# A change to a kernel

A Trainium2 kernel in Tile. Each change is traced through the code before it is run; then its result is given, and at the end why.

## The reference

~~~python
import numpy as np
def setup_inputs():
    batch, n_heads, seq_t, seq_s, channels = 8, 12, 512, 512, 64
    return {
        "x": np.random.randn(batch, n_heads, seq_t, channels).astype(np.float32),
        "y": np.random.randn(batch, n_heads, seq_s, channels).astype(np.float32),
    }
def reference(x: np.ndarray, y: np.ndarray) -> np.ndarray:
    return np.einsum('bhtc,bhsc->bhts', x, y).astype(np.float32)
import numpy as _np_drawn
_drawn = setup_inputs
def setup_inputs():
    _np_drawn.random.seed(105514959)
    return _drawn()
~~~

## The kernel

This version passes the check below.

~~~python
from contextlib import ExitStack
import concourse.bass as bass
import concourse.tile as tile
from concourse import bass_utils, mybir
from concourse._compat import with_exitstack
@with_exitstack
def kernel_body(
    ctx: ExitStack,
    tc: tile.TileContext,
    x: bass.AP,
    y: bass.AP,
    out: bass.AP,
):
    nc = tc.nc
    B, H, T, C = x.shape
    _, _, S, _ = y.shape
    P = 128
    G = 16
    Q = P // G
    R = T // Q
    NG = B * H // G
    NH = 2 * NG
    V = G // 4
    K = 8
    E = R // K
    D = 32
    SLOTS = 5
    N = K * S
    SINGLE = 2 * V
    SHARED = V * NH - V
    fp32 = mybir.dt.float32
    bf16 = mybir.dt.bfloat16
    u32 = mybir.dt.uint32
    COPY = mybir.ActivationFunctionType.Copy
    assert C == 2 * D and S == T and R == 2 * D and Q * V == D
    assert N == R * C and NG > 2
    xf, yf, of = (a.rearrange("b h t c -> (b h t c)") for a in (x, y, out))
    xv, yv = (a.rearrange("(g p n) -> g p n", p=P, n=N) for a in (xf, yf))
    ov = of.rearrange("(o u h q n) -> o h q u n", u=2, h=V, q=Q * E, n=N)
    ow = of.rearrange("(o a j q n) -> o j q a n", a=4, j=2, q=Q * E, n=N)
    def buffer(name, width, dtype):
        return nc.alloc_sbuf_tensor(name, [P, width], dtype)[:, :]
    pairs = [buffer(f"pair{i}", 2 * N, fp32) for i in range(3)]
    slots = [p[:, j * N:(j + 1) * N] for p in pairs for j in range(2)]
    extra = slots[SLOTS]
    xks = [
        extra[:, :N // 2].bitcast(bf16) if i == 1 else buffer(f"xk{i}", R * C, bf16)
        for i in range(NG - 1)
    ]
    ybs = [
        [
            extra[:, (2 + h) * N // 4:(3 + h) * N // 4].bitcast(u32)
            if i == 1 else buffer(f"yb{h}{i}", R // 2 * D, u32)
            for i in range(NG - 1 + h)
        ]
        for h in range(2)
    ]
    xbs = [buffer(f"xb{half}", K * E * D, u32) for half in range(2)]
    xTs = [buffer(f"xT{i}", K * D * E, u32) for i in range(2)]
    yTs = [buffer(f"yT{i}", D * R // 2, u32) for i in range(2)]
    pms = [nc.alloc_psum_tensor(f"pm{i}", [P, 4, S], fp32)[:, :, :] for i in range(2)]
    engines = {"act": nc.scalar, "dve": nc.vector, "pool": nc.gpsimd, "pe": nc.tensor, "sp": nc.sync}
    sems, ticks, snaps, writer, readers = {}, {}, {}, {}, {}
    known, own = {e: {} for e in engines}, {e: {} for e in engines}
    def need(name, points, told=True):
        best = {}
        for p, v in points:
            if known[name].get(p, 0) < v:
                best[p] = max(best.get(p, 0), v)
        for p, v in list(best.items()):
            if any(snaps[q, w].get(p, 0) >= v for q, w in best.items() if q != p):
                del best[p]
        for p, v in best.items():
            if told:
                engines[name].wait_ge(sems[p], v)
            known[name][p] = v
            for q, w in snaps[p, v].items():
                known[name][q] = max(known[name].get(q, 0), w)
    def promise(name, reads, writes):
        points = [writer[r] for r in (*reads, *writes) if r in writer]
        points += [v for w in writes for v in readers.get(w, ())]
        if name == "pool" and name in ticks:
            points.append((name, ticks[name]))
        return points
    def record(name, p, step, reads, writes, queue=False):
        at = (p, ticks.get(p, 0) + step)
        ticks[p] = at[1]
        if not queue:
            own[name][p] = at[1]
        snaps[at] = {**known[name], **own[name], p: at[1]}
        for r in reads:
            readers.setdefault(r, []).append(at)
        for w in writes:
            writer[w], readers[w] = at, []
    def signal(p):
        if p not in sems:
            sems[p] = nc.alloc_semaphore(p)
        return sems[p]
    def emit(name, make, reads=(), writes=(), dma=None, by=None, step=1):
        need(name, promise(name, reads, writes))
        p = by or name
        if dma is not None:
            p, step = f"dma{dma}", 16
        make().then_inc(signal(p), step)
        record(name, p, step, reads, writes, dma is not None)
    loaded = {}
    places = [0, 1, 2, 3, 4, 0, 1, 2, 3, 4, 1, 3]
    alone = [0, 2, 4, 0, 1, 3, 2, 4]
    heads = [0, 2, 1, 3]
    held = [[("xk", 1)], [("yb", h, 1, ch) for h in range(2) for ch in range(2)]]
    in_front = ["dve", "pool", "dve", "act"]
    def copy(name, dst, src, reads, writes, by=None):
        emit(
            name,
            lambda: nc.scalar.activation(dst, src, COPY)
            if name == "act"
            else engines[name].tensor_copy(dst, src),
            reads,
            writes,
            by=by,
        )
    def both(*ids):
        return [("slot", i, pm) for i in ids for pm in range(2)]
    def place(ap, pattern):
        name = ap.tensor.name
        return mybir.PhysicalAccessPattern(
            ap=pattern, offset=ap.offset, dtype=ap.dtype, memref=name, memsetref=f"{name}_set"
        )
    def transfer(name, dst, src, to=None, of=None):
        to = to or dst.ap
        of = of or [src.ap[0], *[[1, 1]] * (len(to) - len(src.ap)), *src.ap[1:]]
        return engines[name].add_instruction(
            mybir.InstDMACopy(
                name=nc.get_next_instruction_name(),
                engine=engines[name].engine,
                ins=[place(src, of)],
                outs=[place(dst, to)],
                mode="Copy",
                cce_op=mybir.AluOpType.bypass,
                queue={"sp": "qSPDynamicHW", "pool": "qPoolDynamic"}[name],
            )
        )
    def load(n):
        i = loaded[n] = places[n]
        emit(
            "sp",
            lambda: nc.sync.dma_start(slots[i], (yv if n % 2 else xv)[n // 2]),
            writes=both(i),
            dma=i,
        )
    def compress(n):
        i = loaded.pop(n)
        g = n // 2
        if n % 2 == 0:
            xk = g % (NG - 1)
            copy("act", xks[xk], slots[i], both(i), [("xk", xk)])
            return
        ys = slots[i].rearrange("p (r c) -> p r c", c=C)
        for half in range(2):
            b = g % (NG - 1 + half)
            yv2 = ybs[half][b].bitcast(bf16).rearrange("p (j c w) -> p j w c", j=R // 2, w=2)
            for ch in range(2):
                copy(
                    in_front[2 * half + ch],
                    yv2[ch * 64:(ch + 1) * 64],
                    ys[half * 64:(half + 1) * 64, :, ch * D:(ch + 1) * D].rearrange(
                        "p (j w) c -> p j w c", w=2
                    ),
                    both(i),
                    [("yb", half, b, ch)],
                )
    def mix(i, name, part):
        g, half = divmod(i, 2)
        ch, u = divmod(part, 2)
        lo = half * 64 + u * D
        xk = g % (NG - 1)
        xv2 = xbs[half].bitcast(bf16).rearrange("p (k e c u) -> p k e c u", k=K, e=E, u=2)
        copy(
            name,
            xv2[part * D:(part + 1) * D, :, :, :, u],
            xks[xk].rearrange("p (e k c) -> p k e c", e=E, k=K)[lo:lo + D, :, :, ch * D:(ch + 1) * D],
            [("xk", xk)],
            [("xb", half, part)],
        )
    def transposes(i):
        g, half = divmod(i, 2)
        b = g % (NG - 1 + half)
        emit(
            "dve",
            lambda: nc.vector.transpose(
                xTs[half].rearrange("p (k r e) -> p k e r", k=K, e=E),
                xbs[half].rearrange("p (k e c) -> p k e c", k=K, e=E),
            ),
            [("xb", half, part) for part in range(4)],
            [("xT", half)],
        )
        emit(
            "dve",
            lambda: nc.vector.transpose(
                yTs[half].rearrange("p (r j) -> p j r", r=D),
                ybs[half][b].rearrange("p (j c) -> p j c", c=D),
            ),
            [("yb", half, b, ch) for ch in range(2)],
            [("yT", half)],
            by="made",
            step=V,
        )
    def products(half, h, k):
        xT = xTs[half].bitcast(bf16).rearrange("p (k h m) -> p k h m", k=K, h=V)
        yT = yTs[half].bitcast(bf16)
        for j in range(4):
            last = nc.tensor.matmul(
                pms[k // 4][:, j, :], xT[:, k + j, h, :], yT[:, h * S:(h + 1) * S],
                start=True, stop=True,
            )
        return last
    def all_products():
        for p in range(2):
            nc.tensor.nop().then_inc(signal(f"free{p}"), 1)
        with nc.Fori(1, V * NH + 1, 2 * V, engines=[nc.tensor.engine]) as first:
            for half in range(2):
                for j, h in enumerate(heads):
                    at = half * V + j
                    if j == 0:
                        nc.tensor.wait_ge(sems["made"], first + (half * V + V - 1))
                    for p in range(2):
                        nc.tensor.wait_ge(sems[f"free{p}"], first + at)
                        products(half, h, 4 * p).then_inc(signal("pe"), 1)
    def halves(o, s):
        to, mine = ov[o // V, heads[o % V]], slots[s]
        mid, step = N // 2, to.ap[0][0]
        emit("sp", lambda: nc.sync.dma_start(to[:, :, :mid], mine[:, :mid]), reads=both(s), dma=s)
        for b in range(2):
            for u in range(2):
                for p, n, k in ((32 * b, 8, 4), (32 * b + 16, 1, 1), (32 * b + 20, 6, 3), (32 * b + 64, 16, 8)):
                    dst = to[p // 2:p // 2 + n, u, mid:]
                    src = mine[p + u:p + u + 2 * n - 1:2, mid:]
                    dims = [[step * n // k, k], [step, n // k], dst.ap[-1]]
                    emit("pool", lambda: transfer("pool", dst, src, dims), reads=[("slot", s, 1)], dma="pool")
                p = 32 * b + 18 + u
                dst, src = to[p // 2:p // 2 + 1, u, mid:], mine[p:p + 1, mid:]
                four = [[mid // 4, 4], [1, mid // 4]]
                emit(
                    "sp", lambda: transfer("sp", dst, src, [dst.ap[0], *four], [src.ap[0], *four]),
                    reads=[("slot", s, 1)], dma="few",
                )
    def store(o):
        i, j = divmod(o, V)
        if o == SHARED:
            halves(o, (o - SINGLE) // 2 % 3 * 2)
        elif o == SHARED + 1:
            s = (o - SINGLE) // 2 % 3 * 2 + 1
            emit("sp", lambda: nc.sync.dma_start(ov[i, heads[j]], slots[s]), reads=both(s), dma=s)
        elif o < SINGLE:
            s = alone[o]
            emit("sp", lambda: nc.sync.dma_start(ov[i, heads[j]], slots[s]), reads=both(s), dma=s)
        elif o % 2:
            n = (o - SINGLE) // 2 % 3
            emit(
                "sp", lambda: transfer("sp", ow[i, heads[j - 1]], pairs[n]),
                reads=both(2 * n, 2 * n + 1), dma=2 * n,
            )
    def result(o):
        s = alone[o] if o < SINGLE else (o - SINGLE) // 2 % 3 * 2 + o % 2
        ot = slots[s].rearrange("p (r s) -> p r s", s=S)
        for k in range(0, K, 4):
            pm = k // 4
            half = o // V % 2
            reads, writes = [("xT", half), ("yT", half)], [("pm", pm)]
            signal("pe")
            need("pe", promise("pe", reads, writes), told=False)
            record("pe", "pe", 1, reads, writes)
            copy(
                "dve" if o == V * NH - 1 else "act", ot[:, k:k + 4, :], pms[pm],
                [("pm", pm)], [("slot", s, pm), *(held[pm] if s == SLOTS else ())], by=f"free{pm}",
            )
        store(o)
    def prepare(i):
        if i < NH:
            transposes(i)
        if i + 1 < NH:
            for part in range(4):
                mix(i + 1, "dve", part)
    with tc.tile_critical():
        for n in range(SLOTS):
            load(n)
    tc.close()
    tc.compile()
    for p in range(2):
        ticks[f"free{p}"] = 1
    for half, name in enumerate(("dve", "pool")):
        emit(
            name,
            lambda: engines[name].memset(xbs[half], 0.0),
            writes=[("xb", half, part) for part in range(4)],
        )
    for n in range(2 * NG):
        if n == 11:
            result(3)
        compress(n)
        mix(n // 4, "pool", n % 4)
        if n == 4:
            transposes(0)
        if n < 5:
            load(n + SLOTS)
        elif n in (6, 8):
            load(n // 2 + 7)
        if n > 7 and n < 11:
            result(n - 8)
        if n == 9:
            transposes(1)
    prepare(2)
    for o in range(V, V * NH):
        result(o)
        if o % V == V - 1:
            prepare(o // V + 2)
    emit("sp", nc.sync.nop)
    all_products()
    last = f"dma{(V * NH - SINGLE - 2) // 2 % 3 * 2}"
    others = [p for p in sems if p != last]
    need("pool", [(p, ticks[p]) for p in others])
    for p in others:
        nc.gpsimd.sem_clear(sems[p])
    need("pool", [(last, ticks[last])])
    nc.gpsimd.sem_clear(sems[last])
_INS = ['x', 'y']
_OUTS = [((8, 12, 512, 512), 'float32')]
def kernel(**inputs):
    import numpy as _np
    import concourse.bacc as _bacc
    import concourse.tile as _tile
    from concourse import mybir as _mybir
    from concourse.bass_utils import run_bass_kernel_spmd as _run
    nc = _bacc.Bacc("TRN2", target_bir_lowering=False, num_devices=1)
    arrays, args = {}, []
    for name in _INS:
        a = _np.ascontiguousarray(inputs[name])
        if a.dtype.kind in "iu":
            a = a.astype(_np.int64)
        arrays[f"in_{name}_dram"] = a
        args.append(nc.dram_tensor(f"in_{name}_dram", a.shape, _mybir.dt.from_np(a.dtype), kind="ExternalInput").ap())
    for i, (shape, dtype) in enumerate(_OUTS):
        dt = _mybir.dt.from_np(_np.dtype(dtype))
        args.append(nc.dram_tensor(f"out_{i}_dram", shape, dt, kind="ExternalOutput").ap())
    with _tile.TileContext(nc) as tc:
        kernel_body(tc, *args)
    r = _run(nc, [arrays], core_ids=[0])
    got = tuple(r.results[0][f"out_{i}_dram"] for i in range(len(_OUTS)))
    return got[0]
~~~

## The check

Each version is built for the chip and then run in the instruction-level simulator with its race detector on. The run must end, and the outputs must be finite and agree with the reference within bounds. A version can fail by a data race, a semaphore race, a deadlock, NaN or inf, wrong values, a read of memory that it has not written, or a refusal by the build. The simulator fills memory that was never written with NaN and refuses most reads of bytes that still belong to an earlier tile. Tile gives a tile its slot at its first write; tiles of one tag take their slots in the order in which the code first writes them, while other ready work may be reordered; a deadlock over slots is found when the kernel is built.

## Change 1, to the kernel above

~~~diff
--- before.py
+++ after.py
@@ -205,19 +205,21 @@
             by="made",
             step=V,
         )
-    def products(half, h, k):
+    def products(half, h, k, apart=False):
         xT = xTs[half].bitcast(bf16).rearrange("p (k h m) -> p k h m", k=K, h=V)
         yT = yTs[half].bitcast(bf16)
         for j in range(4):
-            last = nc.tensor.matmul(
-                pms[k // 4][:, j, :], xT[:, k + j, h, :], yT[:, h * S:(h + 1) * S],
-                start=True, stop=True,
-            )
+            for u in range(2 if apart else 1):
+                last = nc.tensor.matmul(
+                    pms[k // 4][u * 64:u * 64 + (64 if apart else P), j, :],
+                    xT[:, k + j, h, u::2 if apart else 1], yT[:, h * S:(h + 1) * S],
+                    start=True, stop=True,
+                )
         return last
     def all_products():
         for p in range(2):
             nc.tensor.nop().then_inc(signal(f"free{p}"), 1)
-        with nc.Fori(1, V * NH + 1, 2 * V, engines=[nc.tensor.engine]) as first:
+        with nc.Fori(1, V * (NH - 2) + 1, 2 * V, engines=[nc.tensor.engine]) as first:
             for half in range(2):
                 for j, h in enumerate(heads):
                     at = half * V + j
@@ -226,28 +228,45 @@
                     for p in range(2):
                         nc.tensor.wait_ge(sems[f"free{p}"], first + at)
                         products(half, h, 4 * p).then_inc(signal("pe"), 1)
-    def halves(o, s):
+        for o in range(V * (NH - 2), V * NH):
+            if o % V == 0:
+                nc.tensor.wait_ge(sems["made"], o + V)
+            for p in range(2):
+                nc.tensor.wait_ge(sems[f"free{p}"], o + 1)
+                products(o // V % 2, heads[o % V], 4 * p, o == SHARED).then_inc(signal("pe"), 1)
+    def shares(o, s):
         to, mine = ov[o // V, heads[o % V]], slots[s]
-        mid, step = N // 2, to.ap[0][0]
-        emit("sp", lambda: nc.sync.dma_start(to[:, :, :mid], mine[:, :mid]), reads=both(s), dma=s)
-        for b in range(2):
-            for u in range(2):
-                for p, n, k in ((32 * b, 8, 4), (32 * b + 16, 1, 1), (32 * b + 20, 6, 3), (32 * b + 64, 16, 8)):
-                    dst = to[p // 2:p // 2 + n, u, mid:]
-                    src = mine[p + u:p + u + 2 * n - 1:2, mid:]
-                    dims = [[step * n // k, k], [step, n // k], dst.ap[-1]]
-                    emit("pool", lambda: transfer("pool", dst, src, dims), reads=[("slot", s, 1)], dma="pool")
-                p = 32 * b + 18 + u
-                dst, src = to[p // 2:p // 2 + 1, u, mid:], mine[p:p + 1, mid:]
-                four = [[mid // 4, 4], [1, mid // 4]]
-                emit(
-                    "sp", lambda: transfer("sp", dst, src, [dst.ap[0], *four], [src.ap[0], *four]),
-                    reads=[("slot", s, 1)], dma="few",
+        for p, n, k in ((32, 32, 8), (96, 32, 8), (0, 16, 4), (16, 1, 1), (20, 12, 3), (64, 32, 8)):
+            q, u = p % 64, p // 64
+            dst, src = to[q:q + n, u], mine[p:p + n]
+            dims = [[N * n // k, k], [N, n // k], [1, N]]
+            emit("pool", lambda: transfer("pool", dst, src, dims), reads=both(s), dma="pool")
+    def again():
+        half, h = SHARED // V % 2, heads[SHARED % V]
+        xT = xTs[half].bitcast(bf16).rearrange("p (k h m) -> p k h m", k=K, h=V)
+        yT = yTs[half].bitcast(bf16)
+        for c in range(3, -1, -1):
+            for j in range(2):
+                last = nc.tensor.matmul(
+                    pms[0][:4 * c + 4, j, :], xT[:, 2 * c + j, h, 32 - 8 * c:40:2], yT[:, h * S:(h + 1) * S],
+                    start=True, stop=True,
                 )
+        return last
+    def rest():
+        half, part = SHARED // V % 2, N // 4
+        to, mine = ov[SHARED // V, heads[SHARED % V]], xks[0][:16].bitcast(fp32)[:, :part]
+        emit("pe", again, [("xT", half), ("yT", half)], [("pm", 0)])
+        copy("dve", mine.rearrange("p (r s) -> p r s", s=S), pms[0][:16, :2], [("pm", 0)], [("xk", 0)])
+        for i in range(1, 4):
+            dst, src = to[16 + i, 0], mine[i::4]
+            emit(
+                "sp", lambda: transfer("sp", dst, src, [[part, 4], [1, part]], list(src.ap)),
+                reads=[("xk", 0)], dma="few",
+            )
     def store(o):
         i, j = divmod(o, V)
         if o == SHARED:
-            halves(o, (o - SINGLE) // 2 % 3 * 2)
+            shares(o, (o - SINGLE) // 2 % 3 * 2)
         elif o == SHARED + 1:
             s = (o - SINGLE) // 2 % 3 * 2 + 1
             emit("sp", lambda: nc.sync.dma_start(ov[i, heads[j]], slots[s]), reads=both(s), dma=s)
@@ -314,8 +333,9 @@
         result(o)
         if o % V == V - 1:
             prepare(o // V + 2)
+    all_products()
+    rest()
     emit("sp", nc.sync.nop)
-    all_products()
     last = f"dma{(V * NH - SINGLE - 2) // 2 % 3 * 2}"
     others = [p for p in sems if p != last]
     need("pool", [(p, ticks[p]) for p in others])
~~~

### Trace

1. Constants: Q=8, R=64, NG=6, NH=12, V=4, K=8, N=4096, SINGLE=8, SHARED=44. The hunks:
- `products` gains `apart`: two 64-column matmuls per bank of `pms`, stationary `u::2`.
- `Fori` ends at `V * (NH - 2) + 1` = 41; outputs 40..47 are unrolled, with waits on `made`, `free0`, `free1`.
- `halves` becomes `shares`: six pool DMAs from `slots[s]` on `dmapool`.
- New `again` (8 matmuls into `pms[0]` banks 0, 1) and `rest` (DVE copy into `xks[0]`, three SP DMAs on `dmafew`).
- `store(44)` calls `shares`.
- The tail order is `all_products()`, `rest()`, SP nop.

2. Do the unrolled waits match the loop? `first` = 1, 9, 17, 25, 33 covers o = first−1+at = 0..39. The loop waited `made >= first + half*V + V - 1` = o+4 and `free >= first + at` = o+1. The tail waits `o + V` at o=40 (44) and o=44 (48), and `o + 1`. `made` reaches 12×4 = 48. Half `o // V % 2` and head `heads[o % V]` agree with `result`. Two `pe` increments per output give 96, as `result` records.

3. `products` without `apart`: u=0, partitions 0:128, columns `0::1`, the old matmul. With `apart` (o=44, half 1, h=`heads[0]`=0): `xT` has 4096 bf16 = 8×4×128, so m=128. The old store mapped partition 2q+u to `to[q, u]`. Now column 2q+u lands on partition 64u+q. Can the second `start=True` spoil the first half of the bank? The Trainium skill ("PSUM — Partial Sum Buffer") states that the flag clears bits, not data, only on the quadrants written, and that different column tiles may share a bank. u=0 writes quadrants 0–1, u=1 quadrants 2–3, both contract over all 128 rows, and nothing accumulates. The output starts at partition 0 or 64, both legal tile positions.

4. `shares`: s = 36//2 % 3 × 2 = 0. With `q, u = p % 64, p // 64`:
- (32,32,8): u=0, q 32–63; (96,32,8): u=1, q 32–63.
- (0,16,4): u=0, q 0–15; (16,1,1): u=0, q 16; (20,12,3): u=0, q 20–31.
- (64,32,8): u=1, q 0–31.

In `(o u h q n)` the q step is N. For (20,12,3) `dims` = [[4N,3],[N,4],[1,N]], twelve rows in order against twelve partitions. Left unstored: u=0, q=17, 18, 19, that is columns 34, 36, 38. These fall to `rest`.

5. Ordering of `shares`: `reads=both(s)` makes pool wait for both copies of result 44 through `free1 >= 46` (start 1, plus 45 copies), whose snapshot holds `free0` at 46. The removed SP DMA took its wait and one `dma0` increment with it; `ticks` follows the emitted code. Is slot 0 rewritten while the DMAs fly? o=45 uses slot 1, o=46 and 47 use 19 % 3 × 2 = 2 and 3. No writer follows, so `dmapool` is waited on only at its total, 96.

6. `again`, by hand, bank j, k = 2c+j:
- c=3: columns 8..38, 16 of them, partitions 0–15; partitions 12–15 hold 32, 34, 36, 38.
- c=2: columns 16..38, partitions 0–11; 8–11 hold 32..38.
- c=1: columns 24..38, partitions 0–7; 4–7 hold 32..38.
- c=0: columns 32..38, partitions 0–3.

Column counts equal `4 * c + 4` each time. Each later matmul overwrites lower partitions only and clears the bits of quadrant 0; by the page in step 3 the bytes it does not write keep their data and stay readable. The Trainium skill ("TensorE: Matmul & The Clock Gate") states that matmuls start and end in program order, so c=0 lands last and the increment on `last` covers all eight. Partition 4c+i then holds q=16+i, rows k=2c and 2c+1.

7. Values in `rest`: `xks[0]` is its own 4096-bf16 buffer, 2048 fp32 per partition, so `[:, :part]` with part=1024 fits. `pms[0][:16, :2]` is 16×2×512, matching the rearranged `mine`. `mine[i::4]` is partitions i, i+4, i+8, i+12, that is c=0..3. The destination [[1024,4],[1,1024]] from `to[16 + i, 0]` puts c at offset 1024c = rows 2c, 2c+1 of 512. i=1..3 gives q=17..19, exactly the gap of step 4, with no DRAM overlap. The partition step sits in dim 0. `place` now receives a bitcast view, with its own fp32 dtype and offset; how the builder names that view is not printed.

8. Is `again` ordered after the last read of `pms[0]`? `emit("pe", again, ..., [("pm", 0)])` gathers the writer (pe, 95) and the reader (free0, 49), the DVE copy of result 47. The untold `need` of result 47 left `known["pe"]["free0"]` at 48, so `wait_ge(free0, 49)` is emitted; (pe, 95) lies in its snapshot. 49 needs every increment. Meanwhile DVE may read `pms[1]`, four other banks. `xT`, `yT` half 1 were last written by `transposes(11)`, covered by `made >= 48`, and `prepare(12)`, `prepare(13)` emit nothing.

9. The DVE copy waits `pe >= 97`. Its write of `("xk", 0)` gathers the ACT writer for g=5 and the DVE readers `mix(10)`, `mix(11)`, all recorded under that name. Its DVE neighbour, the copy of `pms[1]`, touches other bytes; the new copy has a single PSUM input. The SP DMAs read `("xk", 0)` and wait for that `dve` tick. `dmafew` is shared by three DMAs and waited on only at 48.

10. A cycle? PE needs `free0 >= 49`, from a DVE copy needing `pe >= 95`, already issued. DVE then needs 96, then 97. SP issues the pair store of 46/47 before the `rest` DMAs and needs only `free0`, `free1`, then `dve`. Every chain points backward.

11. Clears against waits. The nop follows SP's new wait on `dve`, so `need("pool", ...)` on the `sp` tick orders that wait before `sem_clear`. PE's wait on `free0` precedes tick 97, DVE's wait on `pe` precedes its last tick, and both are among `others` or in their snapshots. `last` = dma(38//2 % 3 × 2) = `dma2`, the final pair store, unchanged. No buffer is added.

12. Weighing: the semaphore counts match, the nine DMAs tile output 44 exactly once, and no unordered access was found. The riskiest new access is `again` overwriting `pms[0]` after result 47, closed by the `free0 >= 49` wait that `emit("pe", again, ...)` produces; next is the DVE read of partitions 4–15, closed in step 6. A refusal of the strided narrow stationary operand or of the bitcast DMA source remains possible but is not shown by the code. The version should pass.

Verdict before the run: it passes the check (chance of passing: 82 in 100).

### Result

The version passed the check.

## Why change 1 passed

A near version failed with a data race:

~~~text
RaceCondition: Single-core race (core 0)
WRITE(out_0_dram) without proper synchronization with prior op WRITE(out_0_dram) that updates dmapool to 48, but this WRITE only waited on dmapool >= 0. Both are SDMA packets (numbered per (queue, engine) ring, over the whole run, in the order their producers registered them): prior is packets on SWDGE queue 0 (qPoolDynamic) engines 0,1,2,3,4,5,6,7,8,9,10,11,12,13,14,15 (#2 on engine 0); current is packets on SWDGE queue 0 (qPoolDynamic) engines 0,1,2,3,4,5,6,7,8,9,10,11,12,13,14,15 (#3 on engine 0): the two DMAs spray these bytes over their engines differently (or the simulator does not know  [cut]
[cut]
~~~

From that version to this one (the hunks that bear on the fault; one other is left out):

~~~diff
--- before.py
+++ after.py
@@ -206,17 +206,19 @@
             step=V,
         )
-    def products(half, h, k):
+    def products(half, h, k, apart=False):
         xT = xTs[half].bitcast(bf16).rearrange("p (k h m) -> p k h m", k=K, h=V)
         yT = yTs[half].bitcast(bf16)
         for j in range(4):
-            last = nc.tensor.matmul(
-                pms[k // 4][:, j, :], xT[:, k + j, h, :], yT[:, h * S:(h + 1) * S],
-                start=True, stop=True,
-            )
+            for u in range(2 if apart else 1):
+                last = nc.tensor.matmul(
+                    pms[k // 4][u * 64:u * 64 + (64 if apart else P), j, :],
+                    xT[:, k + j, h, u::2 if apart else 1], yT[:, h * S:(h + 1) * S],
+                    start=True, stop=True,
+                )
         return last
     def all_products():
         for p in range(2):
             nc.tensor.nop().then_inc(signal(f"free{p}"), 1)
-        with nc.Fori(1, V * NH + 1, 2 * V, engines=[nc.tensor.engine]) as first:
+        with nc.Fori(1, V * (NH - 2) + 1, 2 * V, engines=[nc.tensor.engine]) as first:
             for half in range(2):
                 for j, h in enumerate(heads):
@@ -227,13 +229,16 @@
                         nc.tensor.wait_ge(sems[f"free{p}"], first + at)
                         products(half, h, 4 * p).then_inc(signal("pe"), 1)
+        for o in range(V * (NH - 2), V * NH):
+            if o % V == 0:
+                nc.tensor.wait_ge(sems["made"], o + V)
+            for p in range(2):
+                nc.tensor.wait_ge(sems[f"free{p}"], o + 1)
+                products(o // V % 2, heads[o % V], 4 * p, o == SHARED).then_inc(signal("pe"), 1)
     def shares(o, s):
         to, mine = ov[o // V, heads[o % V]], slots[s]
-        step, line = to.ap[0][0], to.ap[1][0]
         for p, n, k in ((32, 32, 8), (96, 32, 8), (0, 16, 4), (16, 1, 1), (20, 12, 3), (64, 32, 8)):
-            dst, src = to[p // 2:(p + n + 1) // 2], mine[p:p + n]
-            if n > 1:
-                dims = [[step, n], [1, N]]
-            else:
-                dims=[[step,1],[1,N]]
+            q, u = p % 64, p // 64
+            dst, src = to[q:q + n, u], mine[p:p + n]
+            dims = [[N * n // k, k], [N, n // k], [1, N]]
             emit("pool", lambda: transfer("pool", dst, src, dims), reads=both(s), dma="pool")
     def again():
@@ -254,5 +259,5 @@
         copy("dve", mine.rearrange("p (r s) -> p r s", s=S), pms[0][:16, :2], [("pm", 0)], [("xk", 0)])
         for i in range(1, 4):
-            dst, src = to[8 + i // 2, i % 2], mine[i::4]
+            dst, src = to[16 + i, 0], mine[i::4]
             emit(
                 "sp", lambda: transfer("sp", dst, src, [[part, 4], [1, part]], list(src.ap)),
~~~

The six pool DMAs of `shares` and the three SP DMAs of `rest` all write output 44. `emit` records no DRAM name for them, so no wait separates them and only disjoint destinations protect them. The Trainium skill ("DMA: Bandwidth & Descriptors") states the rule: a shared queue does not order two DMAs' writes, only the completion semaphore does.

`q, u = p % 64, p // 64` with `to[q:q + n, u]` keeps them disjoint. For u=0 they write q 32–63, 0–15, 16 and 20–31; for u=1, q 32–63 and 0–31. That is 125 rows, and `to[16 + i, 0]` adds q 17–19 for 128. `apart` puts column 2q+u on partition 64u+q, so consecutive partitions match consecutive q.

The near version started at `to[p // 2]` and walked `[[step, n], [1, N]]`. `step` is the q step N, so every DMA stayed on u=0: rows 16–47, 48–79, 0–15, 8, 10–21, 32–63. The third, (0,16,4), brings `dmapool` to 48, the prior write in the message. The current write, next on engine 0 and waiting only `dmapool >= 0`, is likely (16,1,1), whose row 8 lies inside 0–15. Its `to[8 + i // 2, i % 2]` at i=2 also hits row 9 there, an overlap that the printed message does not report.

The trace in hindsight. Steps 4 and 7 decided it by tiling output 44 into 125 + 3 disjoint rows. Step 12 ranked `again` on `pms[0]` as riskiest, while the near version's race lies in the DRAM destinations that step 4 had closed. Step 7 rested on unprinted builder naming of the bitcast view. The pass settles that the build accepts that DMA source and the strided narrow stationary operand, and that the simulator accepts step 6's read of partitions 4–15; a chip run is not run.

To carry over. When one store is split into several DMAs with no wait between them, list each destination's rows from its offset and hand-written steps, and check that together they cover the output exactly once.
